# Query, key and value projections moved ahead of the conformer-convolution projections, with attention and convolution-tap schedules re-timed

A Trainium2 kernel in raw Bass, reviewed for correctness before it was run.

## The reference

~~~python
import jax
import jax.numpy as jnp
from jax import lax
import numpy as np
D_MODEL = 1024
BATCH = 1
SEQ = 512
DEPTH = 2
DEC_BATCH = 8
DEC_SEQ = 1
PAST_LEN = 2048
PAGE_SIZE = 128
N_BRANCH = 4
BRANCH_WIDTH = D_MODEL // 2
SC_CONV_W = 3
CF_CONV_W = 31
N_HEADS = 8
N_KV_HEADS = 2
HEAD_DIM = 64
GROUP = N_HEADS // N_KV_HEADS
WINDOW = 128
ATTN_BLOCK = 128
ROPE_THETA = 10000.0
GLA_HEADS = 4
GLA_DK = 64
GLA_DV = BRANCH_WIDTH // GLA_HEADS
GLA_GATE_RANK = 16
GLA_GATE_NORM = 16.0
GLA_CHUNK = 64
D_FF = -(-8 * D_MODEL // (3 * 256)) * 256
NEG_INF = -1e30
RMS_EPS = 1e-6
LN_EPS = 1e-5
IN_SPLITS = (BRANCH_WIDTH, BRANCH_WIDTH, BRANCH_WIDTH,
             BRANCH_WIDTH, BRANCH_WIDTH,
             N_HEADS * HEAD_DIM, N_KV_HEADS * HEAD_DIM, N_KV_HEADS * HEAD_DIM,
             GLA_HEADS * GLA_DK, GLA_HEADS * GLA_DK, GLA_HEADS * GLA_DV,
             GLA_HEADS * GLA_DV, GLA_GATE_RANK,
             N_BRANCH * D_MODEL)
IN_WIDTH = sum(IN_SPLITS)
IN_SPLIT_POINTS = tuple(int(s) for s in np.cumsum(IN_SPLITS)[:-1])
kernel_name = 'hybrid_gated_branch_decoder_step'
def rms_norm(x, g):
    xf = x.astype(jnp.float32)
    y = xf * lax.rsqrt(jnp.mean(xf * xf, axis=-1, keepdims=True) + RMS_EPS)
    return (y * g.astype(jnp.float32)).astype(x.dtype)
def layer_norm(x, g, b):
    xf = x.astype(jnp.float32)
    mu = jnp.mean(xf, axis=-1, keepdims=True)
    xc = xf - mu
    y = xc * lax.rsqrt(jnp.mean(xc * xc, axis=-1, keepdims=True) + LN_EPS)
    return (y * g.astype(jnp.float32) + b.astype(jnp.float32)).astype(x.dtype)
def rope(x, pos):
    half = HEAD_DIM // 2
    inv = ROPE_THETA ** (-jnp.arange(half, dtype=jnp.float32) / half)
    ang = pos.astype(jnp.float32)[:, None] * inv[None, :]
    cos = jnp.cos(ang)[None, :, None, :]
    sin = jnp.sin(ang)[None, :, None, :]
    xf = x.astype(jnp.float32)
    x1, x2 = xf[..., :half], xf[..., half:]
    return jnp.concatenate([x1 * cos - x2 * sin, x2 * cos + x1 * sin], axis=-1).astype(x.dtype)
def causal_dwconv(buf, u, w, b=None):
    width = w.shape[0]
    ucat = jnp.concatenate([buf.astype(u.dtype), u], axis=1)
    y = lax.conv_general_dilated(ucat, w[:, None, :].astype(u.dtype), window_strides=(1,), padding='VALID',
                                 dimension_numbers=('NWC', 'WIO', 'NWC'), feature_group_count=u.shape[-1])
    if b is not None:
        y = y + b
    return y, ucat[:, ucat.shape[1] - (width - 1):]
def sliding_window_attention(q, k, v, k_buf, v_buf, start, sinks):
    B, L = q.shape[0], q.shape[1]
    W = k_buf.shape[1]
    qb_size = min(ATTN_BLOCK, L)
    nb = -(-L // qb_size)
    Lp = nb * qb_size
    pad = ((0, 0), (0, Lp - L), (0, 0), (0, 0))
    new_k_buf = jnp.concatenate([k_buf, k], axis=1)[:, -WINDOW:]
    new_v_buf = jnp.concatenate([v_buf, v], axis=1)[:, -WINDOW:]
    k_all = jnp.concatenate([k_buf, jnp.pad(k, pad)], axis=1)
    v_all = jnp.concatenate([v_buf, jnp.pad(v, pad)], axis=1)
    idx = (jnp.arange(nb) * qb_size)[:, None] + jnp.arange(qb_size + W)[None, :]
    kb = k_all[:, idx]
    vb = v_all[:, idx]
    qb = jnp.pad(q, pad).reshape(B, nb, qb_size, N_KV_HEADS, GROUP, HEAD_DIM)
    s = jnp.einsum('bnqkgd,bnskd->bnkgqs', qb, kb, preferred_element_type=jnp.float32) * (HEAD_DIM ** -0.5)
    qpos = start + jnp.arange(Lp).reshape(nb, qb_size)
    kpos = start - W + idx
    delta = qpos[:, :, None] - kpos[:, None, :]
    valid = (delta >= 0) & (delta < WINDOW) & (kpos[:, None, :] >= 0)
    s = jnp.where(valid[None, :, None, None], s, NEG_INF)
    sink = sinks.astype(jnp.float32).reshape(1, 1, N_KV_HEADS, GROUP, 1)
    m = jnp.maximum(jnp.max(s, axis=-1), sink)
    p = jnp.exp(s - m[..., None])
    denom = jnp.sum(p, axis=-1) + jnp.exp(sink - m)
    p = (p / denom[..., None]).astype(v.dtype)
    o = jnp.einsum('bnkgqs,bnskd->bnqkgd', p, vb).reshape(B, Lp, N_HEADS * HEAD_DIM)[:, :L]
    return o, new_k_buf, new_v_buf
def gla_recurrence(q, k, v, log_a, S0):
    B, L = q.shape[0], q.shape[1]
    C = min(GLA_CHUNK, L)
    n = -(-L // C)
    Lp = n * C
    pad = ((0, 0), (0, Lp - L), (0, 0), (0, 0))
    f32 = jnp.float32
    qf = jnp.pad(q.astype(f32) * (GLA_DK ** -0.5), pad).reshape(B, n, C, GLA_HEADS, GLA_DK)
    kf = jnp.pad(k.astype(f32), pad).reshape(B, n, C, GLA_HEADS, GLA_DK)
    vf = jnp.pad(v.astype(f32), pad).reshape(B, n, C, GLA_HEADS, GLA_DV)
    la = jnp.pad(log_a.astype(f32), pad).reshape(B, n, C, GLA_HEADS, GLA_DK)
    bcum = jnp.cumsum(la, axis=2)
    b_last = bcum[:, :, -1:]
    qe = qf * jnp.exp(bcum)
    ke = kf * jnp.exp(-bcum)
    kd = kf * jnp.exp(b_last - bcum)
    causal = jnp.tril(jnp.ones((C, C), dtype=bool))
    A = jnp.where(causal, jnp.einsum('bnthd,bnshd->bnhts', qe, ke), 0.0)
    o_intra = jnp.einsum('bnhts,bnshv->bnthv', A, vf)
    decay = jnp.exp(b_last[:, :, 0])
    def step(S, inp):
        qe_c, kd_c, v_c, dec_c = inp
        o_c = jnp.einsum('bthd,bhdv->bthv', qe_c, S)
        S = dec_c[..., None] * S + jnp.einsum('bthd,bthv->bhdv', kd_c, v_c)
        return S, o_c
    xs = (jnp.moveaxis(qe, 1, 0), jnp.moveaxis(kd, 1, 0), jnp.moveaxis(vf, 1, 0), jnp.moveaxis(decay, 1, 0))
    S, o_inter = lax.scan(step, S0.astype(f32), xs)
    o = o_intra + jnp.moveaxis(o_inter, 0, 1)
    return o.reshape(B, Lp, GLA_HEADS, GLA_DV)[:, :L], S
def trunk_layer(x, start, sc_buf, cf_buf, k_buf, v_buf, gla_state,
                norm_mix, w_in, conv_short, conv_conf, conv_conf_b, conf_ln_g, conf_ln_b,
                q_norm, k_norm, attn_sinks, w_gla_gate, b_gla_gate, gla_norm, w_branch, w_out,
                norm_ffn, w_ffn_in, w_ffn_out):
    B, L, _ = x.shape
    dt = x.dtype
    xn = rms_norm(x, norm_mix)
    proj = xn @ w_in
    (sc_h, sc_b, sc_c, cf_a, cf_b, aq, ak, av, gq, gk, gv, gg, ga, gates) = jnp.split(proj, IN_SPLIT_POINTS, axis=-1)
    conv_u, new_sc = causal_dwconv(sc_buf, sc_c * sc_h, conv_short)
    o_a = sc_b * conv_u
    c, new_cf = causal_dwconv(cf_buf, cf_a * jax.nn.sigmoid(cf_b), conv_conf, conv_conf_b)
    o_b = jax.nn.silu(layer_norm(c, conf_ln_g, conf_ln_b))
    pos = start + jnp.arange(L)
    q = rope(rms_norm(aq.reshape(B, L, N_HEADS, HEAD_DIM), q_norm), pos)
    k = rope(rms_norm(ak.reshape(B, L, N_KV_HEADS, HEAD_DIM), k_norm), pos)
    v = av.reshape(B, L, N_KV_HEADS, HEAD_DIM)
    o_c, new_k, new_v = sliding_window_attention(q, k, v, k_buf.astype(dt), v_buf.astype(dt), start, attn_sinks)
    log_a = jax.nn.log_sigmoid((ga @ w_gla_gate + b_gla_gate).astype(jnp.float32)) / GLA_GATE_NORM
    o_d, new_S = gla_recurrence(gq.reshape(B, L, GLA_HEADS, GLA_DK), gk.reshape(B, L, GLA_HEADS, GLA_DK),
                                gv.reshape(B, L, GLA_HEADS, GLA_DV), log_a.reshape(B, L, GLA_HEADS, GLA_DK), gla_state)
    o_d = (rms_norm(o_d.astype(dt), gla_norm) * jax.nn.silu(gg.reshape(B, L, GLA_HEADS, GLA_DV))).reshape(B, L, BRANCH_WIDTH)
    branches = jnp.stack([o_a, o_b, o_c, o_d], axis=2)
    branch_d = jnp.einsum('blrc,rcd->blrd', branches, w_branch)
    g = jax.nn.sigmoid(gates.reshape(B, L, N_BRANCH, D_MODEL))
    merged = jnp.einsum('blrd,blrd->bld', g, branch_d)
    x = x + merged @ w_out
    hu = rms_norm(x, norm_ffn) @ w_ffn_in
    h_gate, h_up = jnp.split(hu, 2, axis=-1)
    x = x + (jax.nn.silu(h_gate) * h_up) @ w_ffn_out
    return x, new_sc, new_cf, new_k, new_v, new_S.astype(dt)
def setup_inputs(seed: int = 0) -> dict:
    key = jax.random.key(seed)
    ks = jax.random.split(key, 25)
    f32 = jnp.float32
    def nrm(k, shape, scale):
        return scale * jax.random.normal(k, shape, f32)
    def gain(k, shape):
        return 1.0 + 0.02 * jax.random.normal(k, shape, f32)
    win_buf = min(WINDOW, PAST_LEN)
    return {
        'x_prompt': nrm(ks[0], (BATCH, SEQ, D_MODEL), 1.0),
        'x_sample': nrm(ks[1], (DEC_BATCH, DEC_SEQ, D_MODEL), 1.0),
        'cache_swa_k': nrm(ks[2], (DEPTH, DEC_BATCH, win_buf, N_KV_HEADS, HEAD_DIM), 1.0),
        'cache_swa_v': nrm(ks[3], (DEPTH, DEC_BATCH, win_buf, N_KV_HEADS, HEAD_DIM), 1.0),
        'state_sconv': nrm(ks[4], (DEPTH, DEC_BATCH, SC_CONV_W - 1, BRANCH_WIDTH), 1.0),
        'state_cconv': nrm(ks[5], (DEPTH, DEC_BATCH, CF_CONV_W - 1, BRANCH_WIDTH), 0.5),
        'state_gla': nrm(ks[6], (DEPTH, DEC_BATCH, GLA_HEADS, GLA_DK, GLA_DV), 1.0),
        'norm_mix': gain(ks[7], (DEPTH, D_MODEL)),
        'w_in': nrm(ks[8], (DEPTH, D_MODEL, IN_WIDTH), D_MODEL ** -0.5),
        'conv_short': nrm(ks[9], (DEPTH, SC_CONV_W, BRANCH_WIDTH), SC_CONV_W ** -0.5),
        'conv_conf': nrm(ks[10], (DEPTH, CF_CONV_W, BRANCH_WIDTH), CF_CONV_W ** -0.5),
        'conv_conf_b': nrm(ks[11], (DEPTH, BRANCH_WIDTH), 0.02),
        'conf_ln_g': gain(ks[12], (DEPTH, BRANCH_WIDTH)),
        'conf_ln_b': nrm(ks[13], (DEPTH, BRANCH_WIDTH), 0.02),
        'q_norm': gain(ks[14], (DEPTH, HEAD_DIM)),
        'k_norm': gain(ks[15], (DEPTH, HEAD_DIM)),
        'attn_sinks': nrm(ks[16], (DEPTH, N_HEADS), 0.5),
        'w_gla_gate': nrm(ks[17], (DEPTH, GLA_GATE_RANK, GLA_HEADS * GLA_DK), GLA_GATE_RANK ** -0.5),
        'b_gla_gate': nrm(ks[18], (DEPTH, GLA_HEADS * GLA_DK), 0.1),
        'gla_norm': gain(ks[19], (DEPTH, GLA_DV)),
        'w_branch': nrm(ks[20], (DEPTH, N_BRANCH, BRANCH_WIDTH, D_MODEL), BRANCH_WIDTH ** -0.5),
        'w_out': nrm(ks[21], (DEPTH, D_MODEL, D_MODEL), D_MODEL ** -0.5),
        'norm_ffn': gain(ks[22], (DEPTH, D_MODEL)),
        'w_ffn_in': nrm(ks[23], (DEPTH, D_MODEL, 2 * D_FF), D_MODEL ** -0.5),
        'w_ffn_out': nrm(ks[24], (DEPTH, D_FF, D_MODEL), D_FF ** -0.5),
    }
def reference(x_prompt, x_sample, cache_swa_k, cache_swa_v, state_sconv, state_cconv, state_gla,
              norm_mix, w_in, conv_short, conv_conf, conv_conf_b, conf_ln_g, conf_ln_b,
              q_norm, k_norm, attn_sinks, w_gla_gate, b_gla_gate, gla_norm, w_branch, w_out,
              norm_ffn, w_ffn_in, w_ffn_out):
    dt = x_prompt.dtype
    bp = x_prompt.shape[0]
    zero_sc = jnp.zeros((bp, SC_CONV_W - 1, BRANCH_WIDTH), dt)
    zero_cf = jnp.zeros((bp, CF_CONV_W - 1, BRANCH_WIDTH), dt)
    zero_kv = jnp.zeros((bp, WINDOW, N_KV_HEADS, HEAD_DIM), dt)
    zero_S = jnp.zeros((bp, GLA_HEADS, GLA_DK, GLA_DV), dt)
    yp, ys = x_prompt, x_sample
    sc_p, cf_p, k_p, v_p, S_p = [], [], [], [], []
    sc_s, cf_s, k_s, v_s, S_s = [], [], [], [], []
    for l in range(DEPTH):
        w = (norm_mix[l], w_in[l], conv_short[l], conv_conf[l], conv_conf_b[l], conf_ln_g[l], conf_ln_b[l],
             q_norm[l], k_norm[l], attn_sinks[l], w_gla_gate[l], b_gla_gate[l], gla_norm[l], w_branch[l], w_out[l],
             norm_ffn[l], w_ffn_in[l], w_ffn_out[l])
        yp, a1, a2, a3, a4, a5 = trunk_layer(yp, 0, zero_sc, zero_cf, zero_kv, zero_kv, zero_S, *w)
        sc_p.append(a1); cf_p.append(a2); k_p.append(a3); v_p.append(a4); S_p.append(a5)
        ys, b1, b2, b3, b4, b5 = trunk_layer(ys, PAST_LEN, state_sconv[l], state_cconv[l], cache_swa_k[l],
                                             cache_swa_v[l], state_gla[l], *w)
        sc_s.append(b1); cf_s.append(b2); k_s.append(b3); v_s.append(b4); S_s.append(b5)
    return (yp, ys,
            jnp.stack(sc_p), jnp.stack(sc_s),
            jnp.stack(cf_p), jnp.stack(cf_s),
            jnp.stack(k_p), jnp.stack(k_s),
            jnp.stack(v_p), jnp.stack(v_s),
            jnp.stack(S_p), jnp.stack(S_s))
_drawn_inputs = setup_inputs
def setup_inputs(seed=0):
    import zlib
    import numpy as np
    out = dict(_drawn_inputs(seed))
    spreads = {}
    factors = {'conv_conf_b': 3.066,
     'conf_ln_g': 5.463,
     'conf_ln_b': 6.088,
     'q_norm': 8.0,
     'k_norm': 2.798,
     'attn_sinks': 64.0,
     'gla_norm': 6.8,
     'norm_ffn': 2.971}
    for name, (base, spread) in spreads.items():
        noise = np.random.default_rng([zlib.crc32(name.encode()), seed]).standard_normal(out[name].shape)
        drawn = base * np.exp(spread * noise) if base else spread * noise
        out[name] = jnp.asarray(drawn.astype(out[name].dtype))
    for name, factor in factors.items():
        out[name] = (out[name] * factor).astype(out[name].dtype)
    return out
~~~

## The kernel before

This version passed the check below.

Parts that the change does not touch are left out, as marked.

~~~python
from contextlib import ExitStack
import numpy as np
import concourse.bass as bass
from concourse import mybir
F32 = mybir.dt.float32
F32R = mybir.dt.float32r
U32 = mybir.dt.uint32
ALU = mybir.AluOpType
ACT = mybir.ActivationFunctionType
AX = mybir.AxisListType.X
P = 128
D_MODEL = 1024
SEQ = 512
DEPTH = 2
NS = 8
T = SEQ + NS
TH = T // 2
BW = 512
KD = D_MODEL // P
KB = BW // P
HEAD = 64
GROUP = 4
NKV = 2
WIN = 128
NQ = NS * NKV * GROUP
CHUNK = 64
NCHUNK = SEQ // CHUNK
NBLK = SEQ // P
D_FF = 2816
FC = D_FF // P
FA = 12
FB = FC - FA
W1, W2 = 3, 31
RMS_EPS, LN_EPS = 1e-6, 1e-5
NEG = -1e30
C_SCH, C_SCB, C_SCC, C_CFA, C_CFB = 0, 512, 1024, 1536, 2048
C_AQ, C_AK, C_AV, C_GQ, C_GK, C_GV, C_GG, C_GA, C_GATE = 2560, 3072, 3200, 3328, 3584, 3840, 4352, 4864, 4880
SLOTS = []
def _add(kind, *chunks):
    for c in chunks:
        SLOTS.append((kind, c))
for _p in (0, 2):
    _add("cfb", _p, _p + 1)
    _add("cfa", _p, _p + 1)
_add("aq", 0, 1, 2, 3)
_add("ak", 0)
_add("av", 0)
for _p in (0, 2):
    _add("sch", _p, _p + 1)
    _add("scc", _p, _p + 1)
    _add("scb", _p, _p + 1)
def _gate_steps(r):
    for half in range(2):
        _add(("gate", r), *range(4 * half, 4 * half + 4))
        _add(("branch", r), *range(4 * half, 4 * half + 4))
_gate_steps(0)
_add("gq", 0, 1)
_add("gk", 0, 1)
_add("gv", 0, 1, 2, 3)
_add("ga", 0)
_add("gg", 0, 1, 2, 3)
_gate_steps(2)
_gate_steps(1)
_gate_steps(3)
NSLOT = len(SLOTS)
FIRST = {}
for _n, _k in enumerate(SLOTS):
    FIRST.setdefault(_k[0], _n)
S_AQ, S_AV, S_SCH, S_GATE_A, S_GA, S_GATE_B = (FIRST[k] for k in ("aq", "av", "sch", ("gate", 0), "ga", ("gate", 1)))
TILE_OF = []
_t = 0
for _kind, _c in SLOTS:
    if isinstance(_kind, tuple) and _kind[0] == "branch":
        TILE_OF.append(([_t], (_c % 2) * KB * P))
        _t += _c % 2
    elif _kind == "ga":
        TILE_OF.append(([_t, _t + 1], 0))
        _t += 2
    else:
        TILE_OF.append(([_t], 0))
        _t += 1
TILES_MIX = _t
TILE_LEN = [1024] * TILES_MIX
for _t in TILE_OF[S_GA][0]:
    TILE_LEN[_t] = 512
LAST_USE = {t: n for n, (ts, _) in enumerate(TILE_OF) for t in ts}
TILE_LEN += [1024] * 2
def last_tile(n):
    return TILE_OF[min(n, NSLOT - 1)][0][-1] + (n + 2 >= NSLOT) + (n + 1 >= NSLOT)
UNITS_MIX = TILES_MIX // 2
UNITS_O = KD // 2
UNITS = UNITS_MIX + UNITS_O + FA + KD + FB + KD
N_O = NSLOT
N_F1A = N_O + KD
N_F2A = N_F1A + 2 * FA
N_F1B = N_F2A + KD
N_F2B = N_F1B + 2 * FB
T_O = TILES_MIX
T_F1A = T_O + KD
T_F2A = T_F1A + 2 * FA
T_F1B = T_F2A + 2 * KD
T_F2B = T_F1B + 2 * FB
ATT = [S_AV + n for n in (7, 9, 11, 13, 19, 21, 24, 28)]
SATT = S_AV + 4
G_VT, G_Z, G_KDT, G_U = S_GA + 1, S_GA + 3, S_GA + 9, S_GA + 13
LN_CONV, LN_SUM, LN_XC, LN_VAR, LN_Y = S_GA - 3, S_GA + 7, S_GA + 8, S_GA + 11, S_GA + 13
G_A = [S_GA + n for n in (15, 19, 21, 23)]
G_S = [S_GA + 26, S_GA + 28]
G_N = S_GA + 30
LO_FIRST = (*range(S_GA + 5, S_GA + 8), *range(G_N, G_N + 6))
TAPS = [(c, w) for w in range(W2) for c in (0, 1)] + [(2, w) for w in range(W2)]
TAPS_AT = {}
_left = len(TAPS)
for _first, _last, _m in ((4, 7, 3), (8, 9, 4), (10, 17, 2), (20, 21, 2), (29, 29, 2), (30, 33, 1), (34, 37, 2),
                          (38, 41, 1), (42, 53, 3)):
    for _n in range(_first, _last + 1):
        TAPS_AT[_n] = min(_m, _left)
        _left -= TAPS_AT[_n]
assert _left == 0, _left
PAR = {}
_at = 0
for _name, _w in (("gffn", KD), ("cs", KB * W1), ("cc", KB * W2), ("ccb", KB), ("lng", KB), ("lnb", KB),
                  ("qn", 1), ("kn", 1), ("sink", NKV * GROUP), ("sink64", 1), ("bg", 2), ("gn", 1), ("wg", 2 * P)):
    PAR[_name] = (_at, _at + _w)
    _at += _w
NPAR = _at
CST = {}
_at = 0
for _name, _w in (("cos", T), ("sin", T), ("amask", 2 * P), ("ident", P), ("ones", P), ("ones64", P), ("rot", P),
                  ("eye8", NS)):
    CST[_name] = (_at, _at + _w)
    _at += _w
NCST = _at
def constants():
    c = np.zeros((P, NCST), np.float32)
    half = HEAD // 2
    inv = np.float32(10000.0) ** (-np.arange(half, dtype=np.float32) / np.float32(half))
    pos = np.concatenate([np.arange(SEQ), np.full(NS, 2048)]).astype(np.float32)
    ang = (pos[:, None] * inv[None, :]).astype(np.float32)
    ang = np.tile(ang.T, (4, 1))
    q = np.arange(P)
    def put(name, v):
        a, b = CST[name]
        c[:v.shape[0], a:b] = v
    put("cos", np.cos(ang))
    put("sin", np.sin(ang))
    key = np.arange(2 * P)
    put("amask", np.where((key[None, :] > q[:, None]) & (key[None, :] <= q[:, None] + P), 0.0, NEG))
    put("ident", np.eye(P))
    put("ones", np.ones((P, P)))
    put("ones64", (q[:, None] // HEAD == q[None, :] // HEAD).astype(np.float32))
    rot = np.zeros((P, P))
    for m in range(P):
        if m % HEAD < half:
            rot[m + half, m] = -1.0
        else:
            rot[m - half, m] = 1.0
    put("rot", rot)
    put("eye8", np.eye(NS))
    s, t = q[:, None], q[None, :]
    glam = ((s // CHUNK == t // CHUNK) & (s <= t)).astype(np.uint32)
    tt = np.arange(T)
    scanm = np.tile(((tt % CHUNK != 0) & (tt < SEQ)).astype(np.float32), (P, 1))
    return c, glam, scanm
def build(nc, wt, xt, gm, par, cst, glam_d, scan_d, kc, vc, scst, ccst, gst,
          yt, o_sc, o_scs, o_cc, o_ccs, o_k, o_ks, o_v, o_vs, o_g, o_gs):
    ctx = ExitStack()
    with ctx:
        at = [2048]
        def place(name, shape, dt=F32, offset=None):
            size = int(np.prod(shape[1:])) * mybir.dt.size(dt)
            off = at[0] if offset is None else offset
            if offset is None:
                at[0] += (size + 31) // 32 * 32
            return nc.alloc_sbuf_tensor_at(name, list(shape), dt, offset=off)
        SL = T * 4
        raw = place("raw", [P, 2, 2048])
# ... lines 178 to 252 left out
        acc = ctx.enter_context(nc.psum_tensor("acc", [P, 2, 2, 512], F32))
        m4 = ctx.enter_context(nc.psum_tensor("m4", [P, 4, 512], F32))
# ... lines 255 to 267 left out
        def sem(name):
            s = ctx.enter_context(nc.semaphore(name))
# ... lines 270 to 276 left out
        signals = {
# ... lines 278 to 355 left out
            "g_state": "the state after each chunk",
            "gg_done": "silu of the output gate",
            "ga_a": "scores, in banks 0 and 1",
            "ga_m": "... masked, in SBUF",
# ... lines 360 to 382 left out
            "ln_o": "silu: branch B's chunk",
            "h_x": "exp(-gate)",
            "h_r": "ln(1 + exp(-gate))",
            "h_e": "sigmoid(gate)",
            "h_t": "silu(gate)",
            "h_h": "silu(gate) * up",
            "h_hi": "... rounded",
            "h_lo": "... and its rest",
# ... lines 391 to 458 left out
        with nc.Fori(0, DEPTH) as layer:
            with nc.Block() as block:
# ... lines 461 to 481 left out
                def _(pe):
# ... lines 483 to 498 left out
                    def side(n):
                        if n == 0:
                            pe.wait_ge(cst_in, 48)
                            sum_over_channels(0, [ssum], "ss_mm")
                        c = n - (S_AQ + 1)
                        if 0 <= c < 5:
                            pe.wait_ge(s["qk_sq"], c + 1)
# ... lines 506 to 512 left out
                            ins.then_inc(s["qk_ss"], 1)
                        c = n - (S_AQ + 3)
                        if 0 <= c < 5:
                            pe.wait_ge(s["qk_n"], c + 1)
# ... lines 517 to 522 left out
                            ins.then_inc(s["qk_r"], 1)
                        if n == S_AV + 3:
                            pe.wait_ge(s["acc_out"], S_AV + 1)
                            pe.wait_ge(s["qk_ln"], 5)
                            for b in range(NBLK):
# ... lines 528 to 549 left out
                        for g in range(NBLK * NKV):
                            blk = g // 2
                            k0 = 0 if blk else 1
                            if n == ATT[g] + 3:
                                pe.wait_ge(s["a_tc"], g + 1)
                                for kc in range(k0, 2):
# ... lines 556 to 561 left out
                        for g in range(NBLK * NKV):
                            blk = g // 2
                            k0 = 0 if blk else 1
                            if n == ATT[g]:
                                if g:
                                    pe.wait_ge(s["a_max"], g)
# ... lines 568 to 574 left out
                                ins.then_inc(s["a_s"], 1)
                            if n == ATT[g] + 2:
                                pe.wait_ge(s["a_p"], g + 1)
                                if g:
# ... lines 579 to 775 left out
                            tile_ready(t + 1)
                            for k in range(count):
                                if ready:
                                    pe.wait_ge(s["h_lo"], before + k + 1)
                                ts = (2 * e + k // half + t0) % 4
                                w = slice((k % half) * P, (k % half) * P + P)
                                ins = product(acc_of(e), whi[:, ts, w], wlo[:, ts, w], hhi[:, k], hlo[:, k],
                                              k == 0, k == count - 1)
                            ins.then_inc(s["acc_done"], 1)
                        for e in range(2):
                            chunk(n0 + e, t0 + 2 * e, e, e == 0)
                        with pe.Fori(1, KD // 2) as i:
                            for e in range(2):
                                chunk(i * 2 + (n0 + e), i * 4 + (t0 + 2 * e), e, False)
                    ffn_in(N_F1A, T_F1A, FA, True)
                    ffn_out(N_F2A, T_F2A, FA, 0)
                    ffn_in(N_F1B, T_F1B, FB, False)
                    ffn_out(N_F2B, T_F2B, FB, FA)
                @block.scalar
                def _(a):
                    st = Steps(a, "act_order")
                    def act(out, in_, func=ACT.Copy, name=None, **kw):
                        return st(nc.scalar.activation(out, in_, func, **kw), name)
                    def load(out, in_, name):
                        a.dma_start(out, in_).then_inc(s[name], 16)
                    def of(d):
                        n = len(d.shape)
                        v = d[bass.ds(layer, 1)]
                        names = " ".join("abcdef"[:n - 1])
                        return v.rearrange(f"z {names} -> (z a) {' '.join('bcdef'[:n - 2])}")
                    def hi(e, ts, length, count=None, free=None, off=0):
                        if count is not None:
                            a.wait_ge(raw_in[e], count)
                        if free is not None:
                            a.wait_ge(s["acc_done"], free)
                        nc.scalar.activation(whi[:, ts, 0:length], raw[:, e, off:off + length], ACT.Copy)\
                            .then_inc(s["hi_done"], 1)
                    def mix_hi(t):
                        hi((t // 2) % 2, t % 4, TILE_LEN[t], 16 * (t // 4) if t % 2 == 0 and t >= 4 else None,
                           LAST_USE[t - 4] + 1 if t >= 4 else None, (t % 2) * 1024)
                    def rsqrt(out, in_, scale, eps, first, last):
                        st.need(act(out, in_, ACT.Ln, first, scale=scale, bias=eps))
                        act(out.rearrange("p a n -> p (a n)"), out.rearrange("p a n -> p (a n)"), ACT.Exp, last,
                            scale=-0.5)
                    def sigmoid(out, in_, name):
                        st.need(act(out, in_, ACT.Exp, scale=-1.0))
                        st.need(act(out, out, ACT.Ln, bias=1.0))
                        act(out, out, ACT.Exp, name, scale=-1.0)
                    hi_next = [2]
                    for t in range(2, 4):
                        mix_hi(t)
                        hi_next[0] += 1
                    load(pr[:], of(par), "par_in")
                    load(kts[:, :, 0:WIN - 1], of(kc), "kts_in")
                    load(cfs[:, :, :, 0:W2 - 1], of(ccst), "conv_in")
                    load(scs[:, :, :, 0:W1 - 1], of(scst), "conv_in")
                    load(gmix[:], gm[bass.ds(layer + 1, 1)].rearrange("z p k -> (z p) k"), "gm_in")
                    def side(n):
                        if n == 2:
                            a.wait_ge(s["par_in"], 16)
                            a.wait_ge(y_out, layer * (KD * 16) + 16)
                            load(vs[0:WIN - 1], of(vc), "vs_in")
                        if n == 8:
                            a.wait_ge(s["cf_written"], KB)
                            load(of(o_cc), cfu[:, :, SEQ:SEQ + W2 - 1], "cf_out")
                            load(of(o_ccs), cfs[:, :, :, 1:W2], "cf_out")
                        if n == S_GATE_A:
                            a.wait_ge(s["sc_written"], KB)
                            load(of(o_sc), scu[:, :, SEQ:SEQ + W1 - 1], "sc_out")
                            load(of(o_scs), scs[:, :, :, 1:W1], "sc_out")
                        c = n - (S_AQ + 2)
                        if 0 <= c < 5:
                            a.wait_ge(s["qk_ss"], c + 1)
                            if c:
                                a.wait_ge(s["qk_n"], c)
                            rsqrt(halves(gt[:, 1]), m_halves(0), 1.0 / HEAD, RMS_EPS, "qk_ln", "qk_rn")
                        if n == SATT:
                            a.wait_ge(s["v_t"], 1)
                            act(vb[:].rearrange("p b n -> p (b n)"), m4[:, 0], name="act_order")
                            st.need(act(vnew, m4[0:NS, 1, 0:P], name="v_copied"))
                            a.wait_ge(s["vs_in"], 16)
                            for b in range(NS):
                                load(vs[WIN - 1:WIN, b], vnew[b:b + 1], "vnew_in")
                        if n == SATT + 1:
                            a.wait_ge(s["s_sub"], 1)
                            act(sprob[:], sprob[:], ACT.Exp, bias=snmax, accum_out=slsum)
                            act(sesink, par_("sink64", rows=NQ), ACT.Exp, "s_exp", bias=snmax)
                            a.wait_ge(s["qk_out"], 5)
                            a.wait_ge(s["s_q"], 1)
                            a.wait_ge(s["vnew_in"], 16 * NS)
                            load(of(o_k), kt[:, SEQ - WIN:SEQ], "kv_out")
                            load(of(o_v), vt[:, SEQ - WIN:SEQ], "kv_out")
                            load(of(o_ks), kts[:], "kv_out")
                            load(of(o_vs), vs[:], "kv_out")
                        for g in range(NBLK * NKV):
                            blk = g // 2
                            k0 = 0 if blk else 1
                            if n == ATT[g] + 3:
                                a.wait_ge(s["a_t"], g + 1)
                                for kc_ in range(k0, 2):
                                    act(probt[:, kc_], m4[:, 2 + kc_], name="a_tc" if kc_ == 1 else None)
                            if n == ATT[g] + 4:
                                a.wait_ge(s["a_o"], g + 1)
                                act(q[:, g % 2 * 2:g % 2 * 2 + 2, blk * P:blk * P + P],
                                    m4[:, 2, 0:2 * P].rearrange("p (h n) -> p h n", h=2), name="a_out")
                            if n == ATT[g] + 1:
                                a.wait_ge(s["a_max"], g + 1)
                                for h in range(GROUP):
                                    act(prob[:, h, k0 * P:2 * P], prob[:, h, k0 * P:2 * P], ACT.Exp,
                                        bias=nmax[:, h:h + 1], accum_out=lsum[:, h:h + 1])
                                act(esink, esink, ACT.Exp, "a_exp")
                        c = n - (ATT[-1] + 5)
                        if 0 <= c < KB:
                            if c == 0:
                                st.need(("a_out", 8))
                                a.wait_ge(s["s_out"], 2)
                                a.wait_ge(s["kv_out"], 64)
                                load(s0[0][:], gst_of(0), "s0_in")
                            act(ohi[1][:, c], q[:, c], name="o_hi")
                        if n == G_VT + 1:
                            a.wait_ge(s["gv_t"], 1)
                            for b in range(NBLK):
                                act(vtok[:, b], m4[:, b], name="gv_c" if b == NBLK - 1 else None)
                        for p in range(2):
                            if n == G_Z + 1 + 2 * p:
# ... lines 901 to 931 left out
                        for b in range(NBLK):
                            if n == G_A[b] + 2:
                                a.wait_ge(s["ga_o"], b + 1)
                                for hh in range(2):
                                    act(gv[:, hh:4:2, b * P:b * P + P],
                                        m4[:, 2 + hh, 0:256].rearrange("p (h n) -> p h n", h=2),
                                        name="ga_out" if hh else None)
                        c = n - S_GATE_B
                        if 0 <= c < KB:
                            if c == 0:
                                a.wait_ge(s["acc_done"], S_GATE_B)
                            a.wait_ge(s["ln_o"], c + 1)
                            act(ohi[1][:, c], cacc[:, c], name="o_hi")
# ... lines 945 to 988 left out
                    for n, (kind, c) in enumerate(SLOTS):
# ... lines 990 to 993 left out
                        if n == 0:
                            a.wait_ge(s["ss_mm"], 1)
                            rsqrt(halves(rstd[:]), m_halves(0), 1.0 / D_MODEL, RMS_EPS, "rstd_ln", "rstd_done")
                        gate = isinstance(kind, tuple) and kind[0] == "gate"
                        if kind == "cfb" or gate or kind == "gg":
                            a.wait_ge(s["acc_out"], n + 1)
                            dst = tmp[:, c % 2] if kind == "gg" else gt[:, c % 4 if gate else c % 2]
                            sigmoid(dst, gg[:, c] if kind == "gg" else dst, "e_done")
                        if kind in ("aq", "ak"):
                            i = n - S_AQ
                            a.wait_ge(s["acc_out"], n + 1)
                            if i:
                                a.wait_ge(s["qk_ss"], i)
                            act(gt[:, 0], q[:, c] if kind == "aq" else kt[:], ACT.Square, "qk_sq")
                        if kind == "scb":
                            a.wait_ge(s["sc_o"], c + 1)
# ... lines 1010 to 1053 left out
                        length = count // 2 * P
                        if not last:
                            with a.Fori(0, KD // 2 - 1) as i:
                                for e in range(2):
                                    ahead(i, e, n0, 1, length, t0 // 2, t0, length)
                            ahead(KD // 2 - 1, 0, n0, 1, length, t0 // 2, t0, length)
                            ahead(KD // 2 - 1, 1, n0, 1, 1024, t0 // 2, t0)
                            return
                        a.wait_ge(s["gm_in"], 16)
                        for j in range(KD):
                            off = length if j < KD - 1 else 1024
                            ahead(j // 2, j % 2, n0, 1, off, t0 // 2, t0, off)
                            a.wait_ge(s["acc_out"], n0 + j + 1)
                            a.dma_start(yt[:, j], x[:, j]).then_inc(y_out, 16)
                            act(xhi[:, j], x[:, j], name="xhi_done", scale=gmix[:, j:j + 1])
                    ffn_in(N_F1A, T_F1A, FA, 0, FA // 2 * P, True)
                    ffn_out(N_F2A, T_F2A, FA, False)
                    ffn_in(N_F1B, T_F1B, FB, FA, FB // 2 * P, False)
                    ffn_out(N_F2B, T_F2B, FB, True)
                    for name, value in (("cf_out", 32), ("sc_out", 32), ("kv_out", 64), ("s0_out", 32),
                                        ("sh_out", 16), ("x_in", 16)):
                        a.wait_ge(s[name], value)
                @block.vector
                def _(dve):
                    st = Steps(dve, "vec_order")
                    def tt(out, in0, in1, op, name=None):
                        return st(nc.vector.tensor_tensor(out, in0, in1, op), name)
                    def stt(out, in0, scalar, in1, op0, op1, name=None):
                        return st(nc.vector.scalar_tensor_tensor(out=out, in0=in0, scalar=scalar, in1=in1, op0=op0,
                                                                 op1=op1), name)
                    def lo(e, ts, length, t, off=0):
                        dve.wait_ge(s["hi_done"], t - 1)
                        nc.vector.tensor_tensor(wlo[:, ts, 0:length], raw[:, e, off:off + length],
                                                whi[:, ts, 0:length].bitcast(F32), ALU.subtract)\
                            .then_inc(s["lo_done"], 1)
                    def mix_lo(t):
                        lo((t // 2) % 2, t % 4, TILE_LEN[t], t, (t % 2) * 1024)
                    def x_lo(k, gain, count):
                        dve.wait_ge(s["xhi_done"], count)
                        stt(xlo[:, k], x[:, k], gain, xhi[:, k].bitcast(F32), ALU.mult, ALU.subtract,
                            "xlo_done")
                    def split(out, in_, hi_, name, ready):
                        dve.wait_ge(s[ready[0]], ready[1])
                        tt(out, in_, hi_.bitcast(F32), ALU.subtract, name)
                    def out_of(n, dst, name="acc_out"):
                        dve.wait_ge(s["acc_done"], n + 1)
                        return tt(halves(dst), acc_of(n % 2), halves(rstd[:]), ALU.mult, "acc_out")
                    dve.wait_ge(cst_in, 48)
                    zero = [st(nc.vector.memset(cfu[:, :, 0:W2 - 1], 0.0))]
                    lo_next = [2]
                    tap = [0]
                    tap_points = {}
                    written = {}
                    exp_index, exp_at = {}, {}
                    for n, (kind, c) in enumerate(SLOTS):
                        if kind in ("cfb", "gg") or (isinstance(kind, tuple) and kind[0] == "gate"):
                            exp_index[n] = len(exp_index) + 1
                            exp_at[kind, c] = exp_index[n]
                    adds = [0]
                    def gla_tmp(p):
                        return (tmp[:, 2], ge[:]) if p == 0 else (tmp[:, 0], tmp[:, 1])
                    def side(n):
                        if n == 4:
                            dve.wait_ge(s["par_in"], 16)
                        if SLOTS[n - 1][0] == "scb":
                            c = SLOTS[n - 1][1]
                            split(olo[0][:, c], sct[:, c % 2], ohi[0][:, c], "o_split", ("o_hi", c + 1))
                        if SLOTS[n - 1][0] == "gg":
                            c = SLOTS[n - 1][1]
                            dve.wait_ge(s["e_done"], exp_index[n - 1])
                            tt(gg[:, c], gg[:, c], tmp[:, c % 2], ALU.mult, "gg_done")
                        c = n - (S_AQ + 4)
                        if 0 <= c < 5:
                            v = q[:, c] if c < GROUP else kt[:]
                            dve.wait_ge(s["qk_r"], c + 1)
                            if c:
                                st.need(("qk_out", c))
                            r1 = tt(halves(gt[:, 2]), m_halves(2), halves(sinm), ALU.mult, "qk_rot")
                            r2 = tt(v, v, cosm, ALU.mult)
                            st.need(r1, r2)
                            tt(v, v, gt[:, 2], ALU.add, "qk_out")
                        c = n - (S_AQ + 2)
                        if 0 <= c < 5:
                            v = q[:, c] if c < GROUP else kt[:]
                            dve.wait_ge(s["qk_rn"], c + 1)
                            stt(v, v, par_("qn" if c < GROUP else "kn"), gt[:, 1], ALU.mult, ALU.mult, "qk_n")
                        if n == SATT:
                            st.need(("qk_out", 5))
                            dve.wait_ge(s["kts_in"], 16)
                            dve.wait_ge(s["qz_zero"], 1)
                            st(nc.vector.tensor_copy(kts[:, :, WIN - 1], kt[:, SEQ:T]))
                            for kv in range(NKV):
                                r = slice(kv * HEAD, kv * HEAD + HEAD)
                                st(nc.vector.tensor_copy(qz[r, :, kv * GROUP:kv * GROUP + GROUP],
                                                         q[r, :, SEQ:T].rearrange("p g b -> p b g")),
                                   "s_q" if kv else None)
                        if n == SATT + 1:
                            dve.wait_ge(s["s_scores"], 1)
                            st.need(st(nc.vector.tensor_scalar(sprob[:], m4[0:NQ, 0, 0:P], HEAD ** -0.5, None,
                                                               ALU.mult)))
                            st.need(st(nc.vector.reduce_max(smax, sprob[:], AX)))
                            st.need(tt(smax, smax, par_("sink64", rows=NQ), ALU.max))
                            st(nc.vector.tensor_scalar(snmax, smax, -1.0, None, ALU.mult), "s_sub")
                        if n == SATT + 2:
                            dve.wait_ge(s["s_exp"], 1)
                            st.need(tt(slsum, slsum, sesink, ALU.add))
                            st.need(st(nc.vector.reciprocal(srl, slsum)))
                            st(nc.vector.tensor_scalar(sprob[:], sprob[:], srl, None, ALU.mult), "s_p")
                        if n == SATT + 3:
                            dve.wait_ge(s["s_t"], 1)
                            st(nc.vector.tensor_copy(pts.rearrange("p b h -> p (b h)"), m4[:, 2, 0:NS * NS]), "s_tc")
                        if n == SATT + 4:
                            dve.wait_ge(s["s_pv"], 1)
                            for kv in range(NKV):
                                r = slice(kv * HEAD, kv * HEAD + HEAD)
                                o = m4[r, 3, 0:NS * NS].rearrange("p (b v g) -> p v g b", b=NS, v=NKV)
                                st(nc.vector.tensor_copy(q[r, :, SEQ:T], o[:, kv]), "s_out")
                        for g in range(NBLK * NKV):
                            blk = g // 2
                            sinks = par_("sink", 0, NKV * GROUP).rearrange("p (v h) -> p v h", v=NKV)\
                                [:, :, g % 2 * 2:g % 2 * 2 + 2]
                            w = slice(0 if blk else P, 2 * P)
                            width = w.stop - w.start
                            if n == ATT[g] + 1:
                                dve.wait_ge(s["a_s"], g + 1)
                                if g:
# ... lines 1180 to 1191 left out
                                st(nc.vector.tensor_scalar(nmax, rmax, -1.0, None, ALU.mult), "a_max")
                            if n == ATT[g] + 2:
                                dve.wait_ge(s["a_exp"], g + 1)
                                st.need(tt(lsum, lsum, esink, ALU.add))
                                st.need(st(nc.vector.reciprocal(rl, lsum)))
                                tt(prob[:, :, w], prob[:, :, w], rl.unsqueeze(2).broadcast_to([P, GROUP, width]),
                                   ALU.mult, "a_p")
                        c = n - (ATT[-1] + 5)
                        if 0 <= c < KB:
                            split(olo[1][:, c], q[:, c], ohi[1][:, c], "o_split", ("o_hi", 4 + c + 1))
# ... lines 1202 to 1270 left out
                        for b in range(NBLK):
                            if n == G_A[b] + 1:
# ... lines 1273 to 1275 left out
                                for hh in range(2):
                                    for p in range(2):
                                        st(nc.vector.copy_predicated(am[:, 2 * hh + p], glam[:],
                                                                     m4[:, hh, p * P:p * P + P]),
                                           "ga_m" if hh and p else None)
                        c = n - S_GATE_B
                        if 0 <= c < KB:
                            split(olo[1][:, c], cacc[:, c], ohi[1][:, c], "o_split", ("o_hi", 8 + c + 1))
# ... lines 1284 to 1319 left out
                    def evac(n, kind, c):
                        gate = isinstance(kind, tuple) and kind[0] == "gate"
                        branch = isinstance(kind, tuple) and kind[0] == "branch"
                        if n == 0:
                            dve.wait_ge(s["rstd_done"], 1)
                        if kind == "cfb":
                            out_of(n, gt[:, c % 2])
                        elif kind == "cfa":
                            r = out_of(n, gt[:, 2 + c % 2])
                            st.need(r)
                            dve.wait_ge(s["e_done"], exp_at["cfb", c])
                            dve.wait_ge(s["conv_in"], 32)
                            u = tt(cfs[:, c, :, W2 - 1], gt[:, 2 + c % 2, SEQ:T], gt[:, c % 2, SEQ:T], ALU.mult)
                            written[("cfu", c)] = tt(cfu[:, c, W2 - 1:W2 - 1 + SEQ], gt[:, 2 + c % 2, 0:SEQ],
                                                     gt[:, c % 2, 0:SEQ], ALU.mult, "cf_written")
                        elif kind == "aq":
                            out_of(n, q[:, c])
                        elif kind == "ak":
                            out_of(n, kt[:])
                        elif kind == "av":
                            out_of(n, vt[:])
                        elif kind == "sch":
                            if n == S_SCH:
                                zero.append(st(nc.vector.memset(scu[:, :, 0:W1 - 1], 0.0)))
                            if c >= 2:
# ... lines 1345 to 1373 left out
                        elif kind == "gv":
                            out_of(n, gv[:, c])
                        elif kind == "ga":
                            out_of(n, tmp[:, 2])
                        elif kind == "gg":
                            out_of(n, gg[:, c])
                        elif gate:
                            if adds[0]:
                                dve.wait_ge(s["add_done"], adds[0] - 3 + c % 4)
                            out_of(n, gt[:, c % 4])
                        elif branch:
                            i = c % 4
                            dve.wait_ge(s["acc_done"], n + 1)
                            dve.wait_ge(s["e_done"], exp_at[("gate", kind[1]), c])
                            if kind[1] == 0:
                                if c == 0:
# ... lines 1390 to 1564 left out
def lay_out(inputs):
# ... lines 1566 to 1570 left out
    qcols = [C_AQ + np.concatenate([g * HEAD + np.arange(HEAD), (GROUP + g) * HEAD + np.arange(HEAD)])
             for g in range(GROUP)]
    start = {"sch": C_SCH, "scb": C_SCB, "scc": C_SCC, "cfa": C_CFA, "cfb": C_CFB, "ak": C_AK, "av": C_AV,
             "gq": C_GQ, "gk": C_GK, "gv": C_GV, "gg": C_GG, "ga": C_GA}
    rows_c = np.concatenate(qcols) - C_AQ
    def tile(w, cols, k0, k1):
        return w[k0 * P:k1 * P][:, cols].reshape(k1 - k0, P, P).transpose(1, 0, 2).reshape(P, -1)
    for l in range(DEPTH):
        tiles = np.zeros((UNITS * 2, P, 1024), np.float32)
        for (kind, c), (ts, off) in zip(SLOTS, TILE_OF):
# ... lines 1581 to 1586 left out
            if isinstance(kind, tuple):
                cols = slice(C_GATE + kind[1] * D_MODEL + c * P, C_GATE + kind[1] * D_MODEL + c * P + P)
            elif kind == "aq":
                cols = qcols[c]
            else:
# ... lines 1592 to 1618 left out
    put("qn", np.tile(f["q_norm"], (1, NKV))[:, :, None])
    put("kn", np.tile(f["k_norm"], (1, NKV))[:, :, None])
    put("sink", np.broadcast_to(f["attn_sinks"][:, None, :], (DEPTH, P, NKV * GROUP)))
    put("sink64", np.tile(f["attn_sinks"], (1, NS))[:, :, None], NS * NKV * GROUP)
# ... lines 1623 to 1639 left out
_OUTS = [("yt", (P, KD, T)), ("o_sc", (DEPTH, P, KB, W1 - 1)), ("o_scs", (DEPTH, P, KB, NS, W1 - 1)),
# ... lines 1641 to 1643 left out
def kernel(**inputs):
# ... lines 1645 to 1648 left out
    ins = [nc.dram_tensor("in_" + k, list(v.shape), mybir.dt.from_np(v.dtype), kind="ExternalInput").ap()
           for k, v in arrays.items()]
    outs = [nc.dram_tensor(k, list(shape), F32, kind="ExternalOutput").ap() for k, shape in _OUTS]
# ... lines 1652 to 1669 left out
~~~

## The change

The query, key and value slots now open each layer, so the long chain of head norm, rope, sample attention and windowed attention starts eight slots earlier and overlaps the convolution projections. The conformer slots follow, and the attention start slots and the number of convolution taps per slot are re-spread to fill the Vector engine's gaps. Two slot numbers tied to the old order, for the convolution-state store and the parameter wait, become relative to `S_CF` and `S_AQ`.

~~~diff
--- before.py
+++ after.py
@@ -38,14 +38,14 @@
 SLOTS = []
 def _add(kind, *chunks):
     for c in chunks:
         SLOTS.append((kind, c))
+_add("aq", 0, 1, 2, 3)
+_add("ak", 0)
+_add("av", 0)
 for _p in (0, 2):
     _add("cfb", _p, _p + 1)
     _add("cfa", _p, _p + 1)
-_add("aq", 0, 1, 2, 3)
-_add("ak", 0)
-_add("av", 0)
 for _p in (0, 2):
     _add("sch", _p, _p + 1)
     _add("scc", _p, _p + 1)
     _add("scb", _p, _p + 1)
@@ -65,9 +65,9 @@
 NSLOT = len(SLOTS)
 FIRST = {}
 for _n, _k in enumerate(SLOTS):
     FIRST.setdefault(_k[0], _n)
-S_AQ, S_AV, S_SCH, S_GATE_A, S_GA, S_GATE_B = (FIRST[k] for k in ("aq", "av", "sch", ("gate", 0), "ga", ("gate", 1)))
+S_AQ, S_AV, S_CF, S_SCH, S_GATE_A, S_GA, S_GATE_B = (FIRST[k] for k in ("aq", "av", "cfb", "sch", ("gate", 0), "ga", ("gate", 1)))
 TILE_OF = []
 _t = 0
 for _kind, _c in SLOTS:
     if isinstance(_kind, tuple) and _kind[0] == "branch":
@@ -99,9 +99,9 @@
 T_F1A = T_O + KD
 T_F2A = T_F1A + 2 * FA
 T_F1B = T_F2A + 2 * KD
 T_F2B = T_F1B + 2 * FB
-ATT = [S_AV + n for n in (7, 9, 11, 13, 19, 21, 24, 28)]
+ATT = [S_AV + n for n in (7, 9, 12, 14, 18, 20, 23, 26)]
 SATT = S_AV + 4
 G_VT, G_Z, G_KDT, G_U = S_GA + 1, S_GA + 3, S_GA + 9, S_GA + 13
 LN_CONV, LN_SUM, LN_XC, LN_VAR, LN_Y = S_GA - 3, S_GA + 7, S_GA + 8, S_GA + 11, S_GA + 13
 G_A = [S_GA + n for n in (15, 19, 21, 23)]
@@ -110,10 +110,11 @@
 LO_FIRST = (*range(S_GA + 5, S_GA + 8), *range(G_N, G_N + 6))
 TAPS = [(c, w) for w in range(W2) for c in (0, 1)] + [(2, w) for w in range(W2)]
 TAPS_AT = {}
 _left = len(TAPS)
-for _first, _last, _m in ((4, 7, 3), (8, 9, 4), (10, 17, 2), (20, 21, 2), (29, 29, 2), (30, 33, 1), (34, 37, 2),
-                          (38, 41, 1), (42, 53, 3)):
+for _first, _last, _m in ((10, 11, 3), (12, 12, 2), (13, 13, 1), (14, 14, 2), (15, 15, 1), (19, 20, 2), (21, 21, 3),
+                          (25, 26, 2), (27, 27, 3), (28, 28, 4), (29, 29, 2), (30, 30, 3), (31, 31, 4), (32, 32, 2),
+                          (33, 33, 3), (34, 35, 2), (36, 53, 3)):
     for _n in range(_first, _last + 1):
         TAPS_AT[_n] = min(_m, _left)
         _left -= TAPS_AT[_n]
 assert _left == 0, _left
@@ -834,9 +835,9 @@
                         if n == 2:
                             a.wait_ge(s["par_in"], 16)
                             a.wait_ge(y_out, layer * (KD * 16) + 16)
                             load(vs[0:WIN - 1], of(vc), "vs_in")
-                        if n == 8:
+                        if n == S_CF + 8:
                             a.wait_ge(s["cf_written"], KB)
                             load(of(o_cc), cfu[:, :, SEQ:SEQ + W2 - 1], "cf_out")
                             load(of(o_ccs), cfs[:, :, :, 1:W2], "cf_out")
                         if n == S_GATE_A:
@@ -1112,9 +1113,9 @@
                     adds = [0]
                     def gla_tmp(p):
                         return (tmp[:, 2], ge[:]) if p == 0 else (tmp[:, 0], tmp[:, 1])
                     def side(n):
-                        if n == 4:
+                        if n == S_AQ + 2:
                             dve.wait_ge(s["par_in"], 16)
                         if SLOTS[n - 1][0] == "scb":
                             c = SLOTS[n - 1][1]
                             split(olo[0][:, c], sct[:, c % 2], ohi[0][:, c], "o_split", ("o_hi", c + 1))
~~~

## The check

The check is the build for the chip, then a run in the instruction-level simulator with its race detector on. The run must end, and the outputs must be finite and agree with the reference within bounds. The ways it can end:

A. it passes
B. a data race: two accesses to the same memory (SBUF, PSUM or DRAM) that nothing orders, a PSUM bank conflict among them
C. a semaphore race: a wait that different increments can meet, or an increment or clear that is not ordered with a wait and can change what the wait sees
D. deadlock or hang: instructions wait on each other for ever, whether the build finds the cycle, the simulator stops, or the run times out
E. NaN or inf turns up in an output or on the way
F. wrong values: finite, but they differ from the reference by more than the check allows
G. a read of memory that was never written or still holds another tile's data, or an access out of bounds
H. the build refuses the kernel: no space, an operand or instruction that the hardware rules do not allow, or a check of the builder such as low-precision accumulation
I. the chip stops the program with an error

## The review, before the run

**New numbering.** `aq` is 0–3, `ak` 4, `av` 5, `cfb` 6, 7, 10, 11 and `cfa` 8, 9, 12, 13. From `sch` at 14 onward the numbers are unchanged. `S_AQ`=0, `S_AV`=5, `S_CF`=6 and `SATT`=9. `ATT` is 12, 14, 17, 19, 23, 25, 28, 31. Every moved slot owns one tile, so tile parity and `S_GA` stay put, and `lay_out` follows `SLOTS`.

**Start of layer.** `evac` waits for `rstd_done` at n == 0 whatever the kind, and ScalarE's `ss_mm` block, which signals it, also runs at n == 0 whatever the kind. PE rewrites banks 0–1 for the first head norm only after `qk_sq` 1. That follows `acc_out` 1, which follows `rstd_done`. Safe.

**Parameters.** `qn` is first read on VectorE in side(2), and the wait at `S_AQ + 2` stands at the head of that call. Taps start at 10. ScalarE waits for `par_in` at n == 2, before `sink64` at 10. Safe.

**`gt` rows, now shared in the other order.**
- `gt[:, 0]`: `cfb` 0 writes it at slot 6 after `acc_done` 7. PE's last norm read is in side(5), before that product. Safe.
- `gt[:, 1]`: ScalarE's last rsqrt is covered by `qk_rn` 5, and VectorE reads it in side(6). `cfb` 1 overwrites it at slot 7. Safe across engines.
- `gt[:, 2]`: the last rope step falls in side(8) (n − 4 = 4), and `cfa` 0 evacuates into the same row at slot 8. Whichever of side and evac runs first, each finishes with the row before the other writes it, so the values are right.

No semaphore separates that read from that write. `acc_done` 9 does not imply `qk_out` 5. Both are VectorE instructions and the hazard is write-after-read. The Trainium skill's "VectorE: DVE Perf Modes" page reports stale same-engine read-after-write, not this order. The old code does guard its own reuse with `if c: st.need(("qk_out", c))`, so a strict race detector could object. This place deserves the least trust.

**Waits that could close a cycle.**
- ScalarE's `cfb` sigmoids wait for `acc_out` 7, 8, 11, 12. `cfa` evacuations wait for `e_done` 1–4, always two slots later.
- ScalarE side(6) needs `qk_ss` 5 and `qk_n` 4, both from step 5. ScalarE side(10) needs `s_sub` from VectorE side(10), and VectorE side(11) needs `s_exp` from ScalarE side(10).
- The store at n == 14 waits for `cf_written` 4, reached at evac(13). Nothing needed for evac(13) lies behind it.
- `exp_index` is rebuilt from `SLOTS`, so the counts follow the new order.
- `qz_zero` is signalled in code not shown. If that memset sat behind `cf_written`, VectorE at 9 would hang. A memset at the start of the layer is more likely.

**Taps.** The new ranges sum to 48 by n = 35, and three per slot gives 93 at n = 50, so the assertion holds. Chunks 0 and 1 are written at slots 8 and 9, before n = 10. Chunk 2 is written at 12 and first tapped at 40. The end at 50 precedes `LN_SUM` at 57.

**Attention spacing.** Gaps are 2, 3, 2, 4, 2, 3, 3. The old gaps included 2, 3 and 4. `ATT[0] - SATT` is still 3, so the hand-over of the `m4` banks from sample attention is unchanged.

**After attention.** `o_hi` for attention moves to 36–39, still after the four `scb` chunks (last at 25), so the thresholds 4 + c + 1 hold. The `s0` load still waits for `s_out` and `kv_out`. An overlap of sample-attention scratch with `gt`, idle in the old window, cannot be excluded from the visible code. `prob` cannot share `gt`, because gates already ran beside attention.

**Numerics.** No arithmetic changes, only placement.

A 0.58, B 0.26, C 0.02, D 0.07, E 0.01, F 0.03, G 0.01, H 0.01, I 0.01

Forecast: A

## The result

The version failed with a data race.

~~~text
RaceCondition: Single-core race (core 0)
WRITE(gt_104) without proper synchronization with prior op READ(gt_104) which is DVE instruction #56, but this WRITE is only synchronized with DVE instructions through #55.
Prior Instruction I-8432 : DVE TensorTensor wait:S[vec_order]>=6 out=[dt.float32@kt_76_set:[[520, 128], [1, 520]]] in=[dt.float32@kt_76_set:[[520, 128], [1, 520]], dt.float32@gt_104_set+1040:[[2080, 128], [1, 520]]] op=AluOpType.add  update:S[qk_out]++1
Current Instruction I-8436 : DVE TensorTensor wait:S[acc_done]>=9 out=[dt.float32@gt_104_set+1040:[[2080, 128], [1, 520]]] in=[dt.float32@acc_set:[[2048, 128], [512, 2], [1, 260]], dt.float32@rstd_54_set:[[520, 128], [1, 520]]] op=AluOpType.mult  update:S[acc_out]++1
~~~

## The repair

A later version passed the same check. Against the failing version:

~~~diff
--- before.py
+++ after.py
@@ -1318,20 +1318,24 @@
                         h = n - (G_N + 2)
                         if 0 <= h < 4:
                             split(olo[0][:, h], gv[:, h], ohi[0][:, h], "o_split", ("o_hi", 12 + h + 1))
                     def evac(n, kind, c):
                         gate = isinstance(kind, tuple) and kind[0] == "gate"
                         branch = isinstance(kind, tuple) and kind[0] == "branch"
                         if n == 0:
                             dve.wait_ge(s["rstd_done"], 1)
                         if kind == "cfb":
+                            if c < 2:
+                                st.need(("qk_n", 5))
                             out_of(n, gt[:, c % 2])
                         elif kind == "cfa":
+                            if c == 0:
+                                st.need(("qk_out", 5))
                             r = out_of(n, gt[:, 2 + c % 2])
                             st.need(r)
                             dve.wait_ge(s["e_done"], exp_at["cfb", c])
                             dve.wait_ge(s["conv_in"], 32)
                             u = tt(cfs[:, c, :, W2 - 1], gt[:, 2 + c % 2, SEQ:T], gt[:, c % 2, SEQ:T], ALU.mult)
                             written[("cfu", c)] = tt(cfu[:, c, W2 - 1:W2 - 1 + SEQ], gt[:, 2 + c % 2, 0:SEQ],
                                                      gt[:, c % 2, 0:SEQ], ALU.mult, "cf_written")
                         elif kind == "aq":
                             out_of(n, q[:, c])
~~~

## Why

**The fault.** The last rope step of the key and the first `cfa` evacuation now fall in the same slot and share `gt[:, 2]`. No semaphore wait orders the first one's read before the second one's write.

With `aq` first, `S_AQ` is 0 and `cfa` 0 is slot 8. In `side(n)` the rope runs for `c = n - (S_AQ + 4)`, so at n = 8 it handles c = 4, the key. Its last line reads row 2:

`tt(v, v, gt[:, 2], ALU.add, "qk_out")`

For `cfa` 0 in the same slot, `evac` runs `out_of(n, gt[:, 2 + c % 2])`, which writes row 2. Its only visible wait is `dve.wait_ge(s["acc_done"], n + 1)`.

**How the message matches.**
- `gt_104_set+1040` is 2 × 520 elements, which is `gt[:, 2]`.
- The prior instruction adds into `kt_76_set` and updates `qk_out`, so it is the rope of c = 4.
- Its wait, `vec_order]>=6`, fits the code shown: one unnamed memset of `cfu` and five unnamed `r2` multiplies.
- The current instruction waits for `acc_done]>=9`, which is n = 8.

The add was preceded by `st.need(r1, r2)`. That wait covers VectorE work up to `r2`, which fits "only synchronized with DVE instructions through #55" if #55 is `r2`. The add itself is #56. `acc_done` 9 adds nothing newer. PE's visible waits on this chain reach `qk_n` 5, signalled in VectorE's side(6), and no visible PE wait reaches `qk_out` 5. The first visible VectorE wait on it, `st.need(("qk_out", 5))` at `n == SATT`, is slot 9, one slot too late.

In the old order the conformer slots came first. `cfa` 2 wrote row 2 at slot 6 and the first rope wrote it at slot 12, behind `qk_r`. PE raises `qk_r` only after `qk_n`, which VectorE signals later than slot 6. The move turned this well-separated reuse into an adjacent one in the opposite direction.

**The repair.** These lines remove the reported race:

`if c == 0: st.need(("qk_out", 5))`

The fifth `qk_out` increment belongs to the very add that reads row 2, so the write now waits for that read to complete. This is a real ordering, not a way of silencing the check. `c == 0` is enough: `cfa` 1 and 3 use row 3, and `cfa` 2 comes later in the stream, behind the same wait.

The lines `if c < 2: st.need(("qk_n", 5))` concern rows 0 and 1 and have nothing to do with this message. Row 1 is read by VectorE's `stt` in side(6) and overwritten by `cfb` 1 at slot 7. In between, side(7) runs its own `st.need(r1, r2)`, and `r2` there is issued after that `stt`. By the detector's prefix accounting the read is already covered. This agrees with the failing run, which got past slots 6 and 7 before it stopped. The last visible reader of row 0 is PE, whose side(5) sums precede `acc_done` 7. So the `qk_n` wait looks like an explicit guard for an order that already held.

**Not settled.** No run shows either half of the repair alone. That the `qk_out` line by itself would pass is not run. The body of `Steps` and the PE products are not printed, so the prefix argument for row 1 rests on the message's wording and on program order.

## On a chip

Nothing shown settles it. The skill page on VectorE reports stale data for a same-engine read after a write with no semaphore between, but measures nothing for a write after a read. Here both instructions walk the 520 elements forward in one in-order queue, so the write should trail the read and the objection may be the checker's alone.

## The review in hindsight

The review named the cause and then chose another letter. It found the row, both instructions and the slot, and said "`acc_done` 9 does not imply `qk_out` 5". It put 0.26 on B and forecast A.

The step that went wrong is this: "Both are VectorE instructions and the hazard is write-after-read. The Trainium skill's 'VectorE: DVE Perf Modes' page reports stale same-engine read-after-write, not this order." It let in-order execution on one engine outweigh its own remark that "a strict race detector could object". But the check runs a race detector, which counts semaphore-proven completion, not likely values.

The passing code already pointed to the answer. The guard the review quoted, `if c: st.need(("qk_out", c))`, protects this very hazard: `r1` writes `gt[:, 2]` after the previous add, on the same engine, has read it. A kernel that spends a wait on that case suggests that the case may need one, though a wait alone does not prove it. The wait at `n == SATT`, now slot 9, would have shown that the first visible VectorE wait for `qk_out` 5 comes after the write.

For row 1 it noted VectorE's own read in side(6) but concluded only "Safe across engines", without naming a wait that orders that read before `cfb` 1's write. By the detector's prefix accounting that read is covered by the `r2` wait in side(7).

## What to carry to other kernels

When work is reordered among slots that share a scratch buffer, list for each row the last reader and the next writer in the new order, including pairs on the same engine. Find the wait that proves the reader has finished. Program order on one engine did not satisfy this race detector for a write after a read. If the old code guards the same kind of reuse with an explicit wait, check whether the new neighbours need one too.
